# A change to a kernel

A Trainium2 kernel in raw Bass. Each change is traced through the code before it is run; then its result is given, and at the end why.

## The inputs

From the reference program:

~~~python
D_MODEL = 1024
BATCH = 1
SEQ = 512
DEPTH = 1
N_MEM = 256
HEAD_DIM = 64
ATTN_WIDTH = D_MODEL // 2
CONV_WIDTH = D_MODEL // 4
XATTN_WIDTH = D_MODEL // 4
N_ATTN_HEADS = ATTN_WIDTH // HEAD_DIM
N_XATTN_HEADS = 4
XATTN_HEAD_DIM = XATTN_WIDTH // N_XATTN_HEADS
MIX_WIDTH = ATTN_WIDTH + CONV_WIDTH + XATTN_WIDTH
IN_PROJ_WIDTH = 3 * ATTN_WIDTH + 3 * CONV_WIDTH + XATTN_WIDTH
DILATED_PATTERNS = ((128, 1), (512, 4), (2048, 16))
CONV_K = 3
D_FF = 4 * D_MODEL
ROPE_THETA = 10000.0
EPS = 1e-6
NEG_INF = -1e30
GRID_W = 64
CTX_LEN = 256
N_MOD = 6
MLA_V = 128
MLA_HEADS = D_MODEL // MLA_V
MLA_NOPE = 128
MLA_ROPE = 64
MLA_QK = MLA_NOPE + MLA_ROPE
MLA_Q_RANK = 3 * D_MODEL // 4
MLA_KV_RANK = D_MODEL // 4
MLA_WIDTH = MLA_HEADS * MLA_V
ROPE_BASE = 10000.0
Q_BLOCK = 128
HG_DK = 128
HG_HEADS = D_MODEL // HG_DK
HG_DV = D_MODEL // HG_HEADS
HG_FDIM = HG_HEADS * HG_DK
HG_WIDTH = HG_HEADS * HG_DV
HG_CHUNK = 64
N_EXPERTS = 32
TOP_K = 4
D_EXPERT = D_MODEL
def setup_inputs(seed=0):
    out = dict(first_inputs(seed))
    for name, value in second_inputs(seed + 1).items():
        if name != "x":
            out[name + "_2"] = value
    return out
def setup_inputs(seed=0):
    import zlib
    import numpy as np
    out = dict(_drawn_inputs(seed))
    spreads = {}
    factors = {'g_conv_out': 2.922,
     'g_xattn_out': 2.709,
     'ctx_2': 8.0,
     'c_ctx_2': 5.487,
     'b_mod_2': 4.014,
     'norm_mix_g_2': 8.0,
     'mla_q_norm_g_2': 8.0,
     'w_q_b_2': 5.348,
     'mla_kv_norm_g_2': 8.0,
     'hg_lb_logits_2': 8.0,
     'hg_norm_g_2': 8.0,
     'norm_ffn_g_2': 6.242,
     'b_router_2': 35.258,
     'b_gate_up_2': 55.432,
     'b_down_2': 200.0,
     'final_norm_g_2': 26.611}
    for name, (base, spread) in spreads.items():
        noise = np.random.default_rng([zlib.crc32(name.encode()), seed]).standard_normal(out[name].shape)
        drawn = base * np.exp(spread * noise) if base else spread * noise
        out[name] = jnp.asarray(drawn.astype(out[name].dtype))
    for name, factor in factors.items():
        out[name] = (out[name] * factor).astype(out[name].dtype)
    return out
~~~

## The kernel

This version passes the check below. Parts that the changes do not touch are left out, as marked.

~~~python
import numpy as np
import concourse.bass as bass
from concourse import mybir
from contextlib import ExitStack
P = 128
D = 1024
DC = D // P
T = 512
TT = T // P
M = 256
TA = T + M
AC = TA // P
DFF = 4096
HEADS1, DH1 = 8, 64
EPS = 1e-6
NEG = -1e30
SLOT = 2048
RING = 5
N_EXP, TOPK = 32, 4
N_BLOCKS = T * TOPK // P + N_EXP
N_ROWS = (N_BLOCKS + 1) * P
MT = 24
MC = 1024
LEVELS = 7
C_Q, C_KV, C_KR, C_HQ, C_ZF, C_ZB, C_V, C_G, C_P7, C_P8 = 0, 768, 1024, 1088, 2112, 3136, 4160, 5184, 6208, 7232
VECS = [("g_pre_mix", 8), ("g_mem", 8), ("conv_w", 6), ("g_attn_out", 4), ("g_conv_out", 2), ("g_xattn_out", 2),
# ... lines 27 to 29 left out
VEC_AT = {}
# ... lines 31 to 34 left out
N_VEC = _n
CONSTS = [("ident", P), ("ones", P), ("rot", P), ("band", T), ("levels", 15 * P // 4), ("reset", TA),
          ("inv_freq", 1), ("rot_sign", 1), ("axial_cos", T), ("axial_sin", T), ("tri", P), ("expert_no", N_EXP),
          ("block_no", N_BLOCKS), ("token_no", TT)]
CONST_AT = {}
# ... lines 40 to 43 left out
N_CONST = _n
def weight_tiles():
    out = []
    def cols(name, at, n, kc=DC, k0=0):
        out.append((name, k0, kc, [(at, n)], n))
# ... lines 49 to 75 left out
WT = weight_tiles()
NT = len(WT)
def build(nc, wt, xT, memT, ctxT, pos, vecs, consts, wr, br, wgu, bgu, wdn, bdn, out, hrows, tokof, yrows, blk_dram, dbg=None, stop=None):
    fp32, i32, u8 = mybir.dt.float32, mybir.dt.int32, mybir.dt.uint8
    ALU, ACT, AX = mybir.AluOpType, mybir.ActivationFunctionType, mybir.AxisListType
    F = ACT
    ctx = ExitStack()
    with ctx:
        def sb(name, cols, dt=fp32):
            return ctx.enter_context(nc.sbuf_tensor(name, [P, cols], dt))
        def sem(name):
            return ctx.enter_context(nc.semaphore(name))
        def v3(ap, n):
            return ap.rearrange("p (a b) -> p a b", a=n)
# ... lines 90 to 100 left out
        arena = sb("arena", 32000)
        G = ctx.enter_context(nc.psum_tensor("product_banks", [P, 2048], fp32))
        jb = [G[:, 512 * i:512 * i + 512] for i in range(4)]
        S = ctx.enter_context(nc.psum_tensor("score_banks", [P, 1024], fp32))
        PT = ctx.enter_context(nc.psum_tensor("turn_bank", [P, 512], fp32))
        PO = ctx.enter_context(nc.psum_tensor("out_bank", [P, 512], fp32))
        LB = [S[:, 0:512], S[:, 512:1024]]
        def const(name):
            k = dict(CONSTS)[name]
            return cst[:, CONST_AT[name]:CONST_AT[name] + k]
        def vcol(name, i=0, n=1):
            return vec[:, VEC_AT[name] + i:VEC_AT[name] + i + n]
# ... lines 113 to 115 left out
            def __init__(self, at=0):
                self.at = at
            def take(self, cols, n=None):
                a = arena[:, self.at:self.at + cols]
                self.at += cols
                assert self.at <= 32000, self.at
                return v3(a, n) if n else a
        A = Area()
# ... lines 124 to 141 left out
        A = Area(mark_h)
        mix_out = A.take(DC * T, DC)
        ffn = A.take(DFF // P * T, DFF // P)
        A = Area()
# ... lines 146 to 149 left out
        A = Area(mark2)
# ... lines 151 to 159 left out
        A = Area(mark2)
# ... lines 161 to 168 left out
        cum = A.take(2 * TA, 2)
        qq = A.take(T)
        dlt = A.take(2 * TA, 2)
        E = A.take(2 * TA, 2)
        X = A.take(2 * T, 2)
# ... lines 174 to 179 left out
        A = Area(mark2)
        mout2 = A.take(DC * T, DC)
        mw = arena[:, 0:MT * MC].rearrange("p (a b) -> p a b", a=MT)
        A = Area(MT * MC)
# ... lines 184 to 246 left out
        s_vec = sem("vector_step")
# ... lines 248 to 261 left out
        s_ec = sem("decay_exps")
# ... lines 263 to 267 left out
        s_d = sem("level_difference")
        s_e = sem("level_exps")
        s_x = sem("level_operand")
# ... lines 271 to 313 left out
        def tile_ap(t):
            _, _, kc, _, n = WT[t]
            s = t % RING
            return v3(ring[:, s * SLOT:s * SLOT + kc * n], kc)
# ... lines 318 to 320 left out
        def next_tile():
            state["tile"] += 1
            return state["tile"] - 1
        def pair(stage, groups, evacs):
            pairs.append((groups, evacs))
            stages.setdefault(stage, [len(pairs) - 1, len(pairs)])[1] = len(pairs)
# ... lines 327 to 340 left out
        def token_pair(stage, t, src, tiles, wcols, n, dst):
            groups, evacs = [], []
            for i, j in enumerate(tiles):
                w = tile_ap(t)
                mm = [(t, src[:, k, P * j:P * j + P], wcols(w, k)) for k in range(WT[t][2])]
                groups.append([(mm, P, 0, n)])
                evacs.append((dst[i], F.Copy, 1.0, 0.0, P, n))
            pair(stage, groups, evacs)
# ... lines 349 to 401 left out
        def head_part(t, part, src, width):
            w = tile_ap(t)
            return [([(t, w[:, k, P * part:P * part + P], src[:, k, 0:width]) for k in range(DC)], P, 0, width)]
        def head_values(t, tiles):
            w = tile_ap(t)
            return [([(t, ha[:, k, P * j:P * j + P], w[:, k, 0:P]) for k in range(DC)], P, P * i, P) for i, j in enumerate(tiles)]
# ... lines 408 to 410 left out
            def to(dst, func=F.Copy, cols=T):
                return (dst, func, 1.0, 0.0, P, cols)
# ... lines 413 to 428 left out
        def products_in(n):
            return sum(len(mm) for parts in pairs[n][0] for mm, _, _, _ in parts)
        def filled(stage, weights, i):
            a, b = stages[stage]
            total = sum(products_in(n) for n in range(a, b))
            done = total * sum(weights[:i + 1]) // sum(weights)
            n, left = a, done
            while n < b and products_in(n) <= left:
                left -= products_in(n)
                n += 1
            return done, n
        UNIT8, UNIT16, UNIT32 = [1] * 8, [1] * 16, [1] * 32
        HEAD_SLOTS = [18, 4, 13, 2] + [2] * 14 + [5]
        NORMS = [("pre_mix", x, 8, T), ("mem", mem, 8, M), ("attn", yatt, 4, T), ("conv", yconv, 2, T),
                 ("xattn", yxa, 2, T), ("post_mix", mix_out, 8, T), ("pre_mlp", x, 8, T), ("post_mlp", mix_out, 8, T),
                 ("mix2", x, 8, T), ("ctx", cx, 8, M), ("qin", qin, 6, T), ("ckv_lat", ckv, 2, T),
                 ("ckv_ctx", ckv[:, :, T:TA], 2, M)]
        NORMS += [(f"head{n}", osb.unsqueeze(1), 1, T) for n in range(8)]
        NORMS += [("ffn2", x, 8, T), ("final", x, 8, T)]
        NI = {n[0]: i for i, n in enumerate(NORMS)}
        chunk0 = [sum(n[2] for n in NORMS[:i]) for i in range(len(NORMS))]
        UNITS = []
# ... lines 451 to 458 left out
        U_X = len(UNITS)
# ... lines 460 to 465 left out
        U_M = len(UNITS)
# ... lines 467 to 479 left out
        ROPES = [(q1[:, c, :], cosT, sinT, P) for c in range(4)] + [(k1[:, c, :], cosT, sinT, P) for c in range(4)]
# ... lines 481 to 484 left out
        level_half = [P >> (i + 1) for i in range(LEVELS)]
        SEQ = [[4, 5, 0, 1, 2, 3], [5, 4, 3, 2, 1, 0]]
        tab_i = tab.bitcast(i32)
        desti_u = desti.bitcast(mybir.dt.uint32)
        NORM_FINAL = 13
        block = ctx.enter_context(nc.Block())
        @block.sync
        def _(sp):
# ... lines 493 to 501 left out
            if dbg is None:
# ... lines 503 to 510 left out
                def load_expert(e, b):
# ... lines 512 to 515 left out
                    for t in range(MT):
                        if b is not None:
                            sp.wait_ge(s_used, b * MT + (t + 1 - MT))
                        if t < 16:
                            k, hf = t % 8, t // 8
                            src = wgu[bass.ds(e, 1), P * k:P * k + P, MC * hf:MC * hf + MC]
                        else:
                            k = t - 16
                            src = wdn[bass.ds(e, 1), P * k:P * k + P, :]
                        sp.dma_start(mw[:, t, :], src.rearrange("a p n -> (a p) n")).then_inc(s_w[t], 16)
                load_expert(sp.value_load(tab_i[0:1, 0:1], min_val=0, max_val=N_EXP - 1), None)
                with sp.Fori(1, nb) as b:
                    load_expert(sp.value_load(tab_i[0:1, bass.ds(b, 1)], min_val=0, max_val=N_EXP - 1), b)
                sp.wait_ge(s_norm, NORM_FINAL)
                sp.dma_start(out, fin).then_inc(s_end, 16)
                sp.wait_ge(s_end, 16)
            if dbg is not None:
                sp.wait_ge(s_hg if stop == "hg" else s_res, 1 if stop == "x1" else 8 if stop == "hg" else 2)
                src = x if stop != "hg" else ymla
                sp.dma_start(dbg, src).then_inc(s_end, 16)
                sp.wait_ge(s_end, 16)
        @block.gpsimd
        def _(gp):
            gp.dma_start(ang.bitcast(i32), pos.partition_broadcast(P)).then_inc(s_pos, 16)
            gp.dma_start(mem, memT).then_inc(s_tok, 16)
            gp.memset(zeros, 0.0).then_inc(s_zero, 1)
            gp.wait_ge(s_zero, 1)
            gp.dma_start(tokof.rearrange("(p n) o -> p (n o)", p=P),
                         zeros.bitcast(i32)[:, 0:N_ROWS // P]).then_inc(s_yclear, 16)
            gp.wait_ge(s_res, 1)
            gp.dma_start(cx, ctxT).then_inc(s_tok, 16)
            if dbg is not None:
                return
            gp.wait_ge(s_hg, 8)
            gp.wait_ge(s_yclear, 16)
            gp.wait_ge(s_dest, 1)
            for i in range(TT):
                for k in range(TOPK):
                    j = TOPK * i + k
                    gp.indirect_dma_start(tokof, bass.IndirectOffsetOnAxis(desti_u[:, j:j + 1], 0),
                                          tokno.bitcast(i32)[:, i:i + 1], None).then_inc(s_scat, 16)
            gp.wait_ge(s_scat, 16 * TT * TOPK)
            gp.wait_ge(s_hst, 16 * TT)
            gp.wait_ge(s_tab, 1)
            nb = gp.value_load(tab_i[0:1, N_BLOCKS:N_BLOCKS + 1], min_val=T * TOPK // P, max_val=N_BLOCKS)
            gp.memset(held[0:1, :], 0.0).then_inc(s_held, 1)
            def hold_waits(n):
                gp.wait_ge(s_held, n)
                gp.tensor_tensor(held[0:1, :], zeros[0:1, 0:1], zeros[0:1, 0:1], ALU.add).then_inc(s_held, 1)
            def gather(row, count, holds=None):
                gp.dma_start(idx_in.bitcast(i32), tokof[bass.ds(row, P), :]).then_inc(s_tk, 16)
                gp.wait_ge(s_tk, count)
                if holds is not None:
                    hold_waits(holds)
                gp.indirect_dma_start(xg, None, hrows, bass.IndirectOffsetOnAxis(idx_in.bitcast(mybir.dt.uint32), 0)).then_inc(s_ga, 16)
            gather(0, 16)
            with gp.Fori(0, nb) as b:
                gp.wait_ge(s_brow, b * 32 + 32)
                gp.wait_ge(s_y, b + 1)
# ... lines 575 to 578 left out
                gather(b * P + P, b * 16 + 32, b * 2 + 2)
            gp.wait_ge(s_yst, nb * 16 + 32)
            for i in range(TT):
                for k in range(TOPK):
                    j = TOPK * i + k
                    if j == 0:
                        gp.wait_ge(s_used, nb * MT)
                        hold_waits(nb * 2 + 1)
                    if j >= 2:
                        gp.wait_ge(s_acc, j - 1)
# ... lines 589 to 591 left out
        def _(pe):
# ... lines 593 to 611 left out
            def products(stage):
                for _ in product_steps(stage):
                    pass
            class Filler:
                def __init__(self, stage, weights):
                    self.steps, self.stage, self.weights, self.done = product_steps(stage), stage, weights, 0
                def fill(self, i):
                    upto, _ = filled(self.stage, self.weights, i)
                    while self.done < upto:
                        next(self.steps)
                        self.done += 1
                    if i == len(self.weights) - 1:
                        next(self.steps, None)
            def norm(name):
                n = NI[name]
                _, _, nch, w = NORMS[n]
                for c in range(nch):
                    g = chunk0[n] + c
                    pe.wait_ge(s_sq, g + 1)
                    nc.tensor.matmul(PT[:, 0:w], ones, sq[:, g % 2, 0:w], start=(c == 0), stop=(c == nch - 1)).then_inc(s_mm, 1)
            def rope(r):
                buf, _, _, rows = ROPES[r]
                if r >= 2:
                    pe.wait_ge(s_rope, r - 1)
                pe.wait_ge(s_rot_in, 1)
                nc.tensor.matmul(LB[r % 2][0:rows, :], rot[0:rows, 0:rows], buf, start=True, stop=True).then_inc(s_rot, 1)
            def scores(u):
                U = UNITS[u]
                if u:
                    pe.wait_ge(s_exp, u)
                for grp in U["sc"]:
                    for i, (l, r, a, b) in enumerate(grp):
                        ins = nc.tensor.matmul(S[:, a:b], l, r, start=(i == 0), stop=(i == len(grp) - 1))
                ins.then_inc(s_sc, 1)
            def values(u):
                U = UNITS[u]
# ... lines 648 to 664 left out
            def attention(a, b, filler=None):
                scores(a)
                for u in range(a, b):
                    if u + 1 < b:
                        scores(u + 1)
                    if filler:
                        filler.fill(u - a)
                    values(u)
# ... lines 673 to 701 left out
            products("down")
            norm("post_mlp")
            if stop == "x1":
                return
            norm("mix2")
            norm("ctx")
            pe.wait_ge(s_norm, 8)
            products("in2")
            norm("qin")
            norm("ckv_lat")
            norm("ckv_ctx")
            pe.wait_ge(s_evac, stages["in2"][1])
            rope(8)
            pe.wait_ge(s_norm, 11)
            products("mla0")
            for g in range(4):
# ... lines 718 to 720 left out
                pe.wait_ge(s_rope, 11 + 2 * g)
                attention(U_M + 8 * g, U_M + 8 * g + 8, Filler(f"mla{g + 1}", UNIT8) if g < 3 else None)
            products("hg0")
            for n in range(8):
                m = n % 2
                filler = Filler(f"hg{n + 1}", HEAD_SLOTS) if n < 7 else None
                def fill(i):
                    if filler:
                        filler.fill(i)
                pe.wait_ge(s_evac, stages[f"hg{n}"][1])
                for d in range(2):
                    fill(2 * d)
                    if d == 0 and n:
                        norm(f"head{n - 1}")
                    pe.wait_ge(s_kd, 2 * n + d + 1)
                    for c in range(AC):
                        ins = nc.tensor.transpose(S[:, P * c:P * c + P], E[:, d, P * c:P * c + P], ident)
                    ins.then_inc(s_kt, 1)
                    fill(2 * d + 1)
                    pe.wait_ge(s_ktc, 2 * n + d + 1)
                    for j in range(5):
                        c = SEQ[d][j]
                        dst = PT[:, P * j:P * j + P] if j < 4 else LB[1][:, 256:384]
                        ins = nc.tensor.matmul(dst, kT[:, c, :], hv[:, c, P * m:P * m + P], start=True, stop=True)
                    ins.then_inc(s_ds, 1)
                    pe.wait_ge(s_st, 2 * n + d + 1)
                for L in range(15):
                    l = 15 * n + L
                    pe.wait_ge(s_x, l + 1)
                    if l >= 2:
                        pe.wait_ge(s_at, l - 1)
                    for c in range(TT):
                        cs_ = slice(P * c, P * c + P)
                        to = LB[L % 2][:, cs_]
                        if L < 14:
                            ins = nc.tensor.matmul(to, X[:, L % 2, cs_], X[:, L % 2, cs_], start=True, stop=True)
                        else:
                            nc.tensor.matmul(to, kk[:, 0, cs_], qq[:, cs_], start=True, stop=False)
                            ins = nc.tensor.matmul(to, kk[:, 1, cs_], qq[:, cs_], start=False, stop=True)
                    ins.then_inc(s_p, 1)
                    if L < 14:
                        fill(4 + L)
                pe.wait_ge(s_at, 15 * n + 15)
                for c in range(TT):
                    cs_ = slice(P * c, P * c + P)
                    nc.tensor.matmul(PO[:, cs_], St[:, 1 + c, :], qe[:, 0, cs_], start=True, stop=False)
                    nc.tensor.matmul(PO[:, cs_], St[:, 5 + 1 + (3 - c), :], qe[:, 1, cs_], start=False, stop=False)
                    ins = nc.tensor.matmul(PO[:, cs_], hv[:, c, P * m:P * m + P], At[:, cs_], start=False, stop=True)
                ins.then_inc(s_o, 1)
                fill(18)
            norm("head7")
            pe.wait_ge(s_hg, 8)
            products("out2")
            if dbg is not None:
                return
            norm("ffn2")
            pe.wait_ge(s_norm, 12)
            pe.wait_ge(s_route_w, 32)
            for i in range(TT):
                ts = slice(P * i, P * i + P)
# ... lines 781 to 799 left out
            pe.wait_ge(s_tab, 1)
            nb = pe.value_load(tab_i[0:1, N_BLOCKS:N_BLOCKS + 1], min_val=T * TOPK // P, max_val=N_BLOCKS)
            def turn(src, dst, signal):
                for c in range(4):
                    ins = nc.tensor.transpose(dst[:, P * c:P * c + P], src[:, P * c:P * c + P], ident)
                ins.then_inc(signal, 1)
# ... lines 806 to 809 left out
            with pe.Fori(0, nb) as b:
# ... lines 811 to 822 left out
                for k in range(DC):
# ... lines 824 to 838 left out
                    ins.then_inc(s_used, 1)
            pe.wait_ge(s_y, nb + 1)
            for i in range(TT):
                pe.wait_ge(s_acc, TOPK * i + TOPK)
# ... lines 843 to 849 left out
        def _(act):
            steps = [0]
            def link(ins):
                steps[0] += 1
                ins.then_inc(s_act, 1)
                act.wait_ge(s_act, steps[0])
            copied = [0]
            def evacuate(stage):
                evacuate_to(stages[stage][1])
            def evacuate_to(b):
                a, copied[0] = copied[0], b
                for n in range(a, b):
                    act.wait_ge(s_pair, n + 1)
                    for m, (dst, func, scale, bias, rows, cols) in enumerate(pairs[n][1]):
                        src = jb[2 * (n % 2) + m][0:rows, 0:cols]
                        if len(dst.shape) == 3:
                            src = v3(src, dst.shape[1])
                        ins = nc.scalar.activation(dst, src, func, bias=bias, scale=scale)
                    ins.then_inc(s_evac, 1)
            def norm_root(name):
                n = NI[name]
                w = NORMS[n][3]
                act.wait_ge(s_ms, n + 1)
                nc.scalar.activation(ms[:, 0:w], ms[:, 0:w], F.Sqrt).then_inc(s_rt, 1)
            def exps(u):
                U = UNITS[u]
                act.wait_ge(s_max, u + 1)
                src = masked[:, 0:U["nk"]] if U["mask"] is not None else S[:, 0:U["nk"]]
                scale = 1.0 if U["mask"] is not None else U["scale"]
                nc.scalar.activation(U["pr"][:, u % 2, 0:U["nk"]], src, F.Exp, bias=small[:, u % 2:u % 2 + 1], scale=scale,
                                     accum_out=small[:, 2 + u % 2:3 + u % 2]).then_inc(s_exp, 1)
            def attention(a, b, stage=None, weights=None):
                exps(a)
                for u in range(a, b):
                    U = UNITS[u]
# ... lines 885 to 887 left out
                    for g in range((nv + 3) // 4):
                        w = P * min(4, nv - 4 * g)
                        act.wait_ge(s_tr, turns0[u] + g + 1)
                        nc.scalar.activation(U["pt"][:, 512 * g:512 * g + w], PT[:, 0:w], F.Copy).then_inc(s_trc, 1)
                    if u + 1 < b:
                        exps(u + 1)
                    act.wait_ge(s_pv, u + 1)
                    nc.scalar.activation(U["dst"], PO[U["rows"], 0:P], F.Copy).then_inc(s_out, 1)
            act.wait_ge(s_zero, 1)
            for half in range(2):
                act.dma_start(yrows[:, 512 * half:512 * half + 512].rearrange("(p b) n -> p b n", p=P),
                              zeros.unsqueeze(1).broadcast_to([P, N_ROWS // P, 512])).then_inc(s_yst, 16)
            norm_root("pre_mix")
            norm_root("mem")
            act.wait_ge(s_ang, 1)
            nc.scalar.activation(sinT, trn, F.Sin).then_inc(s_sin, 1)
            act.wait_ge(s_ang, 2)
            nc.scalar.activation(cosT, ang, F.Sin).then_inc(s_sin, 1)
            act.wait_ge(s_silc, 1)
            nc.scalar.activation(small[:, 16:32], vcol("c_2", 0, 16), F.Sigmoid).then_inc(s_silc, 1)
            evacuate("in1")
# ... lines 909 to 916 left out
            evacuate("down")
            norm_root("post_mlp")
            if stop == "x1":
                return
            norm_root("mix2")
            norm_root("ctx")
            evacuate("in2")
            for n in ("qin", "ckv_lat", "ckv_ctx"):
                norm_root(n)
            evacuate("mla0")
            for g in range(4):
                attention(U_M + 8 * g, U_M + 8 * g + 8, f"mla{g + 1}" if g < 3 else None, UNIT8)
            act.wait_ge(s_lb, 1)
            nc.scalar.activation(small[:, 96:128], small[:, 96:128], F.Exp).then_inc(s_lbe, 1)
            evacuate("hg0")
            for n in range(8):
                m = n % 2
                def drain(i):
                    if n < 7:
                        if i == 0 and n:
                            act.wait_ge(s_hg, n)
                        evacuate_to(filled(f"hg{n + 1}", HEAD_SLOTS, i)[1])
                link(nc.scalar.activation(E[:, 0, 0:T], hq[:, m, :], F.Sigmoid))
                nc.scalar.activation(E[:, 1, 0:T], hg[:, m, :], F.Sigmoid).then_inc(s_sil, 1)
                for d in range(2):
                    act.wait_ge(s_f, 2 * n + d + 1)
                    link(nc.scalar.activation(lnA, lnA, F.Ln))
                    z = zs[:, 2 * d + m, :]
                    nc.scalar.activation(z, z, F.Ln).then_inc(s_ln, 1)
                    act.wait_ge(s_cum, 2 * n + d + 1)
                    link(nc.scalar.activation(E[:, d, :], dlt[:, d, :], F.Exp, scale=-1.0))
                    link(nc.scalar.activation(X[:, d, :], cum[:, d, 0:T], F.Exp))
                    ends = v3(cum[:, d, :], AC)[:, :, P - 1 if d == 0 else 0]
                    nc.scalar.activation(el[:, d, :], ends, F.Exp).then_inc(s_ec, 1)
                    if d == 0 and n:
                        norm_root(f"head{n - 1}")
                    drain(2 * d)
                    act.wait_ge(s_kt, 2 * n + d + 1)
                    nc.scalar.activation(kT.rearrange("p a b -> p (a b)"), S[:, 0:TA], F.Copy).then_inc(s_ktc, 1)
                    drain(2 * d + 1)
                for L in range(14):
                    l = 14 * n + L
                    act.wait_ge(s_d, l + 1)
                    hf = level_half[L % LEVELS]
                    fwd = L < LEVELS
                    dv = dlt[:, L % 2, 0:T].rearrange("p (b s) -> p b s", s=2 * hf)
                    ev = E[:, L % 2, 0:T].rearrange("p (b s) -> p b s", s=2 * hf)
                    up, lo = slice(hf, 2 * hf), slice(0, hf)
                    qh, kh = (up, lo) if fwd else (lo, up)
                    link(nc.scalar.activation(ev[:, :, qh], dv[:, :, qh], F.Exp))
                    nc.scalar.activation(ev[:, :, kh], dv[:, :, kh], F.Exp, scale=-1.0).then_inc(s_e, 1)
                    if L:
                        drain(3 + L)
                drain(17)
                act.wait_ge(s_o, n + 1)
                nc.scalar.activation(osb, PO[:, :], F.Copy).then_inc(s_osb, 1)
                drain(18)
            norm_root("head7")
            evacuate("out2")
            if dbg is not None:
                return
            norm_root("ffn2")
            act.wait_ge(s_top, 1)
            for i in range(TT):
                ins = nc.scalar.activation(prob[:, 4 * i:4 * i + 4], top8[:, i, 0:4], F.Exp, bias=small[:, 144 + i:145 + i],
                                           accum_out=small[:, 148 + i:149 + i])
            ins.then_inc(s_tope, 1)
            for i in range(TT):
                act.wait_ge(s_hT, i + 1)
                nc.scalar.activation(hr[:, i, :], S[:, :], F.Copy).then_inc(s_hc, 1)
            act.wait_ge(s_tab, 1)
            nb = act.value_load(tab_i[0:1, N_BLOCKS:N_BLOCKS + 1], min_val=T * TOPK // P, max_val=N_BLOCKS)
            def copy_turned(n, src, at, signal_in, signal, dst):
                act.wait_ge(signal_in, n)
                d = dst.rearrange("p a b -> p (a b)")[:, 512 * at:512 * at + 512]
                nc.scalar.activation(d, src[:, :], F.Copy).then_inc(signal, 1)
            copy_turned(1, PT, 0, s_xtp, s_xtc, xTb)
            copy_turned(2, PT, 1, s_xtp, s_xtc, xTb)
            with act.Fori(0, nb) as b:
                act.wait_ge(s_glu, b * 2 + 1)
                nc.scalar.activation(sig, glu, F.Sigmoid, scale=1.702).then_inc(s_sig, 1)
                copy_turned(b * 2 + 1, PT, 0, s_atp, s_atc, aT)
                act.wait_ge(s_glu, b * 2 + 2)
                nc.scalar.activation(sig, glu, F.Sigmoid, scale=1.702).then_inc(s_sig, 1)
                copy_turned(b * 2 + 2, PO, 1, s_atp, s_atc, aT)
                copy_turned(b * 2 + 3, PT, 0, s_xtp, s_xtc, xTb)
                copy_turned(b * 2 + 4, PT, 1, s_xtp, s_xtc, xTb)
                act.wait_ge(s_y, b + 2)
                act.dma_start(yrows[bass.ds(b * P, P), :], yb).then_inc(s_yst, 16)
            for i in range(TT):
                act.wait_ge(s_tT, i + 1)
                nc.scalar.activation(yT[:, :, P * i:P * i + P], v3(S[:, :], DC), F.Copy).then_inc(s_tTc, 1)
            norm_root("final")
        @block.vector
        def _(dve):
            steps = [0]
            V = nc.vector
            def link(ins):
                steps[0] += 1
                ins.then_inc(s_vec, 1)
                dve.wait_ge(s_vec, steps[0])
            def norm_stats(name, dim=None):
                n = NI[name]
                _, src, nch, w = NORMS[n]
                for c in range(nch):
                    g = chunk0[n] + c
                    if g >= 2:
                        dve.wait_ge(s_mm, g - 1)
                    V.tensor_tensor(sq[:, g % 2, 0:w], src[:, c, 0:w], src[:, c, 0:w], ALU.mult).then_inc(s_sq, 1)
                dve.wait_ge(s_mm, chunk0[n] + nch)
                V.tensor_scalar(ms[:, 0:w], PT[:, 0:w], 1.0 / (P * nch), EPS, ALU.mult, ALU.add).then_inc(s_ms, 1)
                dve.wait_ge(s_rt, n + 1)
                link(V.reciprocal(rstd[:, 0:w], ms[:, 0:w]))
            def norm_apply(name, dst, gain):
                _, src, nch, w = NORMS[NI[name]]
                for c in range(nch):
                    ins = V.scalar_tensor_tensor(dst[:, c, 0:w], src[:, c, 0:w], gain(c), rstd[:, 0:w], ALU.mult, ALU.mult)
                ins.then_inc(s_norm, 1)
            def norm(name, dst, vname):
                norm_stats(name)
                norm_apply(name, dst, lambda c: vcol(vname, c))
            def rope(r):
                buf, co, si, rows = ROPES[r]
                dve.wait_ge(s_rot, r + 1)
                if r:
                    dve.wait_ge(s_rope, r)
                t = tmp2 if r >= 8 else ang
                link(V.tensor_tensor(t[0:rows, :], LB[r % 2][0:rows, :], si, ALU.mult))
                link(V.tensor_tensor(buf, buf, co, ALU.mult))
                V.tensor_tensor(buf, buf, t[0:rows, :], ALU.add).then_inc(s_rope, 1)
            def maxes(u):
                U = UNITS[u]
                dve.wait_ge(s_sc, u + 1)
                nk = U["nk"]
                nm = small[:, u % 2:u % 2 + 1]
                if U["mask"] is not None:
                    link(V.scalar_tensor_tensor(masked[:, 0:nk], S[:, 0:nk], U["scale"], U["mask"], ALU.mult, ALU.add))
                    link(V.tensor_reduce(nm, masked[:, 0:nk], AX.X, ALU.max))
                    V.tensor_scalar(nm, nm, -1.0, None, ALU.mult).then_inc(s_max, 1)
                else:
                    link(V.tensor_reduce(nm, S[:, 0:nk], AX.X, ALU.max))
                    V.tensor_scalar(nm, nm, -U["scale"], None, ALU.mult).then_inc(s_max, 1)
            def attention(a, b):
                maxes(a)
                for u in range(a, b):
                    U = UNITS[u]
                    dve.wait_ge(s_exp, u + 1)
                    link(V.reciprocal(small[:, 4:5], small[:, 2 + u % 2:3 + u % 2]))
                    pr = U["pr"][:, u % 2, 0:U["nk"]]
                    V.tensor_scalar(pr, pr, small[:, 4:5], None, ALU.mult).then_inc(s_prob, 1)
                    if u + 1 < b:
                        maxes(u + 1)
# ... lines 1069 to 1083 left out
            PI = 3.1415925
# ... lines 1085 to 1116 left out
            def add_normed(name, gain):
                norm_stats(name)
                _, src, nch, w = NORMS[NI[name]]
                for c in range(nch):
                    link(V.scalar_tensor_tensor(src[:, c, :], src[:, c, :], gain(c), rstd[:, :], ALU.mult, ALU.mult))
                    link(V.tensor_tensor(x[:, c, :], x[:, c, :], src[:, c, :], ALU.add))
# ... lines 1123 to 1136 left out
            def modulated(name, dst, j, shift, who):
                norm_stats(name)
                _, src, nch, w = NORMS[NI[name]]
                for c in range(nch):
                    link(V.scalar_tensor_tensor(dst[:, c, 0:w], src[:, c, 0:w], gm[:, j, c:c + 1], rstd[:, 0:w], ALU.mult, ALU.mult))
                    ins = V.tensor_scalar(dst[:, c, 0:w], dst[:, c, 0:w], modv[:, 8 * shift + c, who:who + 1], None, ALU.add)
                    if c < nch - 1:
                        link(ins)
                ins.then_inc(s_norm, 1)
# ... lines 1146 to 1163 left out
            link(V.tensor_tensor(lbe[:, :, 0, :], lbv[:, :, 0, :], lb, ALU.subtract))
            V.tensor_tensor(lbe[:, :, 1, :], lbv[:, :, 1, :], lb, ALU.subtract).then_inc(s_lb, 1)
            dve.wait_ge(s_lbe, 1)
            link(V.tensor_tensor(olb, lbe[:, :, 0, :], lbe[:, :, 1, :], ALU.add))
            link(V.reciprocal(olb, olb))
            link(V.tensor_tensor(lb, lbe[:, :, 0, :], olb, ALU.mult))
            link(V.tensor_scalar(olb, lb, -1.0, 1.0, ALU.mult, ALU.add))
            def merge(n):
                m = n % 2
                dve.wait_ge(s_osb, n + 1)
                norm_stats(f"head{n}")
                link(V.scalar_tensor_tensor(osb, osb, vcol("hg_norm_g_2"), rstd[:, :], ALU.mult, ALU.mult))
                link(V.tensor_tensor(osb, osb, hg[:, m, :], ALU.mult))
                link(V.tensor_tensor(osb, osb, s8[:, m, :], ALU.mult))
                link(V.tensor_tensor(ymla[:, n, :], ymla[:, n, :], s7[:, m, :], ALU.mult))
                V.tensor_tensor(ymla[:, n, :], ymla[:, n, :], osb, ALU.add).then_inc(s_hg, 1)
            for n in range(8):
# ... lines 1181 to 1185 left out
                    for d in range(2):
# ... lines 1187 to 1192 left out
                        link(V.tensor_tensor(z, z, lnA, ALU.add))
                        cd = cum[:, d, :]
                        if d == 0:
                            link(V.tensor_tensor_scan(cd, const("reset"), z, 0.0, ALU.mult, ALU.add))
                        else:
                            link(V.tensor_tensor_scan(cd[:, ::-1], const("reset"), z[:, ::-1], 0.0, ALU.mult, ALU.add))
                        c3 = v3(cd, AC)
                        far = c3[:, :, P - 1:P] if d == 0 else c3[:, :, 0:1]
                        V.tensor_tensor(v3(dlt[:, d, :], AC), c3, far.broadcast_to([P, AC, P]), ALU.subtract).then_inc(s_cum, 1)
                        dve.wait_ge(s_ec, 2 * n + d + 1)
                        link(V.tensor_tensor(qe[:, d, :], qq, X[:, d, :], ALU.mult))
                        V.tensor_tensor(E[:, d, :], E[:, d, :], kk[:, d, :], ALU.mult).then_inc(s_kd, 1)
                        if d == 0 and n:
                            merge(n - 1)
                        dve.wait_ge(s_ds, 2 * n + d + 1)
                        link(V.tensor_copy(St[:, 5 * d, :], PT[:, 0:P]))
                        for j in range(1, 5):
                            src = PT[:, P * j:P * j + P] if j < 4 else LB[1][:, 256:384]
                            c = SEQ[d][j]
                            ins = V.scalar_tensor_tensor(St[:, 5 * d + j, :], St[:, 5 * d + j - 1, :], el[:, d, c:c + 1], src,
                                                         ALU.mult, ALU.add)
                            if j < 4:
                                link(ins)
                        ins.then_inc(s_st, 1)
                    def views(a, hf):
                        return a.rearrange("p (b s) -> p b s", s=2 * hf)
                    def difference(L):
                        hf, d = level_half[L % LEVELS], L // LEVELS
                        c3 = views(cum[:, d, 0:T], hf)
                        ref = c3[:, :, hf - 1:hf] if d == 0 else c3[:, :, hf:hf + 1]
                        nb = T // (2 * hf)
                        V.tensor_tensor(views(dlt[:, L % 2, 0:T], hf), c3, ref.broadcast_to([P, nb, 2 * hf]),
                                        ALU.subtract).then_inc(s_d, 1)
                    def gather(L):
                        dve.wait_ge(s_p, 15 * n + L + 1)
                        if 15 * n + L:
                            dve.wait_ge(s_at, 15 * n + L)
                        mk = level_masks[:, L:L + 1, :].broadcast_to([P, TT, P])
                        V.copy_predicated(v3(At, TT), mk, v3(LB[L % 2], TT)).then_inc(s_at, 1)
                    difference(0)
                    for L in range(14):
                        if L < 13:
                            if L >= 1:
                                pass
                            difference(L + 1)
                        dve.wait_ge(s_e, 14 * n + L + 1)
                        hf, d = level_half[L % LEVELS], L // LEVELS
                        up, lo = slice(hf, 2 * hf), slice(0, hf)
                        qh, kh = (up, lo) if d == 0 else (lo, up)
                        ev, xv = views(E[:, L % 2, 0:T], hf), views(X[:, L % 2, :], hf)
                        link(V.tensor_tensor(xv[:, :, qh], ev[:, :, qh], views(qq, hf)[:, :, qh], ALU.mult))
                        V.tensor_tensor(xv[:, :, kh], ev[:, :, kh], views(kk[:, d, 0:T], hf)[:, :, kh], ALU.mult).then_inc(s_x, 1)
                        if L >= 1:
                            gather(L - 1)
                    V.memset(small[:, 8:9], 0.0).then_inc(s_x, 1)
                    gather(13)
                    gather(14)
            merge(7)
            dve.wait_ge(s_evac, stages["out2"][1])
            for c in range(DC):
                ins = V.scalar_tensor_tensor(x[:, c, :], mout2[:, c, :], modv[:, 16 + c, 0:1], x[:, c, :], ALU.mult, ALU.add)
                if c < DC - 1:
                    link(ins)
            ins.then_inc(s_res, 1)
            if dbg is not None:
                return
            dve.wait_ge(s_res, 2)
# ... lines 1260 to 1267 left out
            hot3 = hot.rearrange("p (a e) -> p a e", e=N_EXP)
            en = const("expert_no").unsqueeze(1).broadcast_to([P, 16, N_EXP])
            i3 = idxf.rearrange("p a b -> p (a b)").unsqueeze(2).broadcast_to([P, 16, N_EXP])
            link(V.tensor_tensor(hot3, en, i3, ALU.is_equal))
            V.tensor_reduce(member, hot.rearrange("p (i k e) -> p i e k", i=TT, k=TOPK), AX.X, ALU.add).then_inc(s_mem, 1)
# ... lines 1273 to 1279 left out
            link(V.tensor_tensor_scan(block_end, ones[:, 0:N_EXP], blocks_of, 0.0, ALU.mult, ALU.add))
            link(V.tensor_tensor(first_row, block_end, blocks_of, ALU.subtract))
            link(V.tensor_scalar(first_row, first_row, float(P), None, ALU.mult))
            link(V.tensor_tensor(rank, v3(PO[:, 128:128 + TT * N_EXP], TT), first_row.unsqueeze(1).broadcast_to([P, TT, N_EXP]), ALU.add))
            for i in range(TT):
                a = hot2.rearrange("p (i k e) -> p i k e", i=TT, k=TOPK)[:, i]
# ... lines 1286 to 1298 left out
            LOOP_STEPS = 5
# ... lines 1300 to 1302 left out
                def step(ins):
                    done[0] += 1
                    ins.then_inc(s_vl, 1)
                    dve.wait_ge(s_vl, b * LOOP_STEPS + done[0])
# ... lines 1307 to 1339 left out
def constants():
    c = np.zeros((P, N_CONST), np.float32)
    def put(name, a):
        c[:, CONST_AT[name]:CONST_AT[name] + dict(CONSTS)[name]] = a
# ... lines 1344 to 1357 left out
        hf = P >> (i + 1)
# ... lines 1359 to 1366 left out
    put("inv_freq", np.tile(inv.astype(np.float32), 4)[:, None])
    row, col = np.repeat(np.arange(T // 64), 64).astype(np.float32), np.tile(np.arange(64), T // 64).astype(np.float32)
    ax = np.float32(10000.0) ** (-np.arange(16, dtype=np.float32) / np.float32(16))
    a = np.concatenate([row[:, None] * ax, col[:, None] * ax], axis=1).T
    put("axial_cos", np.tile(np.cos(a), (4, 1)))
    put("axial_sin", np.tile(np.sin(a), (4, 1)))
# ... lines 1373 to 1378 left out
    def fm(a):
        a = np.asarray(a)
        return np.ascontiguousarray(a.T.reshape(-1, P, a.shape[0]).transpose(1, 0, 2))
# ... lines 1382 to 1401 left out
ORDER = ["wt", "xT", "memT", "ctxT", "pos", "vecs", "consts", "wr", "br", "wgu", "bgu", "wdn", "bdn"]
DEBUG = None
def kernel(**inputs):
# ... lines 1405 to 1408 left out
    args = [nc.dram_tensor(f"in_{k}", arrays[f"in_{k}"].shape, mybir.dt.from_np(arrays[f"in_{k}"].dtype),
                           kind="ExternalInput").ap() for k in ORDER]
    f32, i32 = mybir.dt.float32, mybir.dt.int32
    out = nc.dram_tensor("outT", (P, DC, T), f32, kind="ExternalOutput").ap()
    hrows = nc.dram_tensor("h_rows", (T, D), f32).ap()
    tokof = nc.dram_tensor("token_of_row", (N_ROWS, 1), i32).ap()
    yrows = nc.dram_tensor("y_rows", (N_ROWS, D), f32).ap()
    blk = nc.dram_tensor("block_table", (1, 64), i32).ap()
# ... lines 1417 to 1424 left out
~~~

## The check

Each version is built for the chip and then run in the instruction-level simulator with its race detector on. The run must end, and the outputs must be finite and agree with the reference within bounds. A version can fail by a data race, a semaphore race, a deadlock, NaN or inf, wrong values, a read of memory that it has not written, or a refusal by the build. The simulator fills memory that was never written with NaN and refuses most reads of bytes that still belong to an earlier tile.

## Change 1, to the kernel above

~~~diff
--- before.py
+++ after.py
@@ -544,6 +544,17 @@
                          zeros.bitcast(i32)[:, 0:N_ROWS // P]).then_inc(s_yclear, 16)
             gp.wait_ge(s_res, 1)
             gp.dma_start(cx, ctxT).then_inc(s_tok, 16)
+            for n in range(8):
+                gp.wait_ge(s_ec, 2 * n + 2)
+                for L in range(14):
+                    hf, d = level_half[L % LEVELS], L // LEVELS
+                    nb = T // (2 * hf)
+                    if L >= 2:
+                        gp.wait_ge(s_e, 14 * n + L - 1)
+                    c3 = cum[:, d, 0:T].rearrange("p (b s) -> p b s", s=2 * hf)
+                    ref = c3[:, :, hf - 1:hf] if d == 0 else c3[:, :, hf:hf + 1]
+                    gp.tensor_tensor(dlt[:, L % 2, 0:T].rearrange("p (b s) -> p b s", s=2 * hf), c3,
+                                     ref.broadcast_to([P, nb, 2 * hf]), ALU.subtract).then_inc(s_d, 1)
             if dbg is not None:
                 return
             gp.wait_ge(s_hg, 8)
@@ -1216,25 +1227,13 @@
                         ins.then_inc(s_st, 1)
                     def views(a, hf):
                         return a.rearrange("p (b s) -> p b s", s=2 * hf)
-                    def difference(L):
-                        hf, d = level_half[L % LEVELS], L // LEVELS
-                        c3 = views(cum[:, d, 0:T], hf)
-                        ref = c3[:, :, hf - 1:hf] if d == 0 else c3[:, :, hf:hf + 1]
-                        nb = T // (2 * hf)
-                        V.tensor_tensor(views(dlt[:, L % 2, 0:T], hf), c3, ref.broadcast_to([P, nb, 2 * hf]),
-                                        ALU.subtract).then_inc(s_d, 1)
                     def gather(L):
                         dve.wait_ge(s_p, 15 * n + L + 1)
                         if 15 * n + L:
                             dve.wait_ge(s_at, 15 * n + L)
                         mk = level_masks[:, L:L + 1, :].broadcast_to([P, TT, P])
                         V.copy_predicated(v3(At, TT), mk, v3(LB[L % 2], TT)).then_inc(s_at, 1)
-                    difference(0)
                     for L in range(14):
-                        if L < 13:
-                            if L >= 1:
-                                pass
-                            difference(L + 1)
                         dve.wait_ge(s_e, 14 * n + L + 1)
                         hf, d = level_half[L % LEVELS], L // LEVELS
                         up, lo = slice(hf, 2 * hf), slice(0, hf)
~~~

### Trace

1. The diff, hunk by hunk.
 - Hunk 1 (gpsimd): adds a loop over 8 heads and 14 levels. It waits on `s_ec` and `s_e`, reads `cum[:, d, 0:T]`, writes `dlt[:, L % 2, 0:T]` and increments `s_d`. It sits after the `cx` DMA and before `gp.wait_ge(s_hg, 8)`.
 - - Hunk 2 (vector): removes `difference(L)`, with its call `difference(0)` before the level loop and `difference(L + 1)` at the top of each trip but the last. `gather` and the two X multiplies stay. No wait is removed, but the vector engine no longer increments `s_d`.

2. Operands of the added instruction. `cum` and `dlt` are `A.take(2 * TA, 2)`, slices of `arena`, which is SBUF made by `sb`, so the Trainium skill's ban on GpSimd touching PSUM is not met. At L=0, hf=64 and nb=4, so c3 is [128, 4, 128]; `ref` is [128, 4, 1], broadcast to [128, 4, 128]. At L=6, hf=1, nb=256, shape [128, 256, 2]. At L=7, d=1 and `ref` is `c3[:, :, 64:65]`. These match the removed code. `level_half` and `LEVELS` are defined outside the blocks. Legal on the printed lines.

3. Is `cum` written before GpSimd reads it? The scan into `cd` is linked, and the following subtract into `dlt` increments `s_cum`. ScalarE does `act.wait_ge(s_cum, 2 * n + d + 1)`, then its exps, then `.then_inc(s_ec, 1)`. For n=0 GpSimd waits `s_ec >= 2`, which is met only after d=1; for n=7 it waits 16. Both halves of `cum` are ordered by way of ScalarE.

4. Is `dlt` free at L=0 and L=1? Its earlier reader is `link(nc.scalar.activation(E[:, d, :], dlt[:, d, :], F.Exp, scale=-1.0))`. The link means that read has completed before the `s_ec` increment. Closed for both halves.

5. Is `dlt` free at L>=2? GpSimd waits `s_e >= 14 * n + L - 1`. At n=0, L=2 that is 1, the increment of ScalarE's level 0, whose first exp is linked and whose second carries `s_e`. At L=13 it is 12, given by level 11. At n=7, L=13 it is 110, again level 11 (98+11+1). The slot's last reader is done each time.

6. Do the vector writes of the next head to `cum` and `dlt` overtake GpSimd? In head n the vector engine waits `s_e >= 14 * n + 14` at L=13. ScalarE produced that after `act.wait_ge(s_d, 14 * n + 14)`, which GpSimd's L=13 instruction gives. So that read of `cum` and write of `dlt` precede the next head's scan. This closes through `s_d` and then `s_e`.

7. Counts and cycles. `s_d` gets 14 per head, 112 in all, now from GpSimd only; ScalarE waits l+1 up to 112. `s_e` and `s_ec` still come from ScalarE alone. GpSimd's wait for head n is met by ScalarE before its level loop. ScalarE's wait for level L needs GpSimd's difference L, which needs only ScalarE's level L-2. GpSimd's next work begins with `gp.wait_ge(s_hg, 8)`, so nothing printed needs it earlier. No cycle appears.

8. What did the moved increment also say? Formerly `difference(L + 1)` stood in the vector queue after trip L-1's multiplies. The multiply `V.tensor_tensor(xv[:, :, qh], ev[:, :, qh], ...)` reads `E[:, L % 2]`, and so does the `kh` one. ScalarE at level L writes `E[:, L % 2, 0:T]`, the slot of level L-2, after only `act.wait_ge(s_d, l + 1)`. In the old code the `s_d` for level 2 came from trip 1 of the vector stream, behind trip 0's reads of `E[:, 0]`; the Trainium skill calls the VectorE queue strict FIFO. So `s_d` also carried the release of the E slot. Does the new `s_d` carry it?

9. By hand, n=7.
 - ScalarE level 0 writes E[0] and gives `s_e` = 99. Level 1 writes E[1] and gives 100.
 - GpSimd L=2 waits `s_e >= 14*7 + 2 - 1 = 99`, computes, and gives `s_d` = 101.
 - ScalarE level 2 waits `s_d >= 101`, then writes E[0].
 - The vector engine, woken at `s_e >= 99`, runs the `qh` multiply on E[0], then the `kh` multiply, which increments `s_x`.
 Neither GpSimd nor ScalarE waits on `s_x` or `s_vec` here. The vector reads of E[0] and ScalarE's second write of E[0] share the predecessor `s_e` = 99 and have no order after it.

10. Could `drain` supply the order? Its body is guarded by `if n < 7:`, so for head 7 it emits nothing. ScalarE's level loop then has only the `s_d` wait and its own `s_act` links. For heads 0 to 6, drain after level 1 is `drain(4)`, waiting for pairs filled through slot 4. The tensor engine fills slot 4 after `pe.wait_ge(s_x, l + 1)` for level 0, so a pair ending inside that slot would order level 2's write. Weight 2 of 70 may or may not finish a pair, and `product_steps` is left out. Head 7 does not depend on that.

11. The middle and last trips of head 7. Level 8 writes E[0] after `s_d` = 107; GpSimd L=8 needed `s_e >= 105`, ScalarE's level 6. The vector reads at trip 6 wait `s_e >= 105`: again only a common start. Before trip 6's reads the vector engine must also pass trip 5's `gather(4)`, which waits on `s_p` from the tensor engine, so it can lag well behind. Level 13 writes E[1] after GpSimd's wait for 110 (level 11), with trip 11's reads just as unordered. ScalarE can run ahead through all 14 levels.

12. Other ordering that rested on the vector queue. X is rewritten at trip L after `gather(L - 2)` in trip L-1 waited on `s_p` for level L-2, so the tensor engine's reads of X are finished; unchanged. E at the next head's start is guarded by ScalarE's `act.wait_ge(s_o, n + 1)`, which follows `s_at` = 15n+15 and all the multiplies. Both are intact.

13. Weighing. The added reads and writes of `cum` and `dlt` are ordered, operands are legal and counts agree. The one fault is the lost release of E: ScalarE's level L write against the vector engine's level L-2 reads. It is present on every schedule for head 7 as a missing order, and possible earlier where no pair ends in the slot. Overwritten values would also be wrong, but the race detector should report the unordered accesses first. The forecast is a data race on `E`.

Verdict before the run: it fails with a data race (chance of passing: 4 in 100).

### Result

The version failed with a data race.

~~~text
RaceCondition: Single-core race (core 0)
READ(arena) without proper synchronization with prior op WRITE(arena) which is Activation instruction #482, but this READ is only synchronized with Activation instructions through #479.
Prior Instruction I-7274 : ACT Activation wait:S[level_difference]>=3 out=[dt.float32@arena_set+24848:[[32000, 128], [32, 16], [1, 16]]] in=[dt.float32@arena_set+23312:[[32000, 128], [32, 16], [1, 16]], 0, 1, 0] func=ActivationFunctionType.Exp  update:S[scalar_step]++1
Current Instruction I-9507 : DVE TensorTensor wait:S[level_exps]>=1 out=[dt.float32@arena_set+26432:[[32000, 128], [128, 4], [1, 64]]] in=[dt.float32@arena_set+24896:[[32000, 128], [128, 4], [1, 64]], dt.float32@arena_set+22848:[[32000, 128], [128, 4], [1, 64]]] op=AluOpType.mult  update:S[vector_step]++1
~~~

## Trying a fix

Steps 8 and 9 found it. ACT #482, wait `level_difference` >= 3, is level 2's write of E[0] (base 24832, plus 16); the DVE read at 24896 is trip 0's `qh` multiply, already in head 0. GpSimd must pass on `s_x` of level L-2 before giving `s_d`.

~~~diff
--- before.py
+++ after.py
@@ -552,4 +552,5 @@
                     if L >= 2:
                         gp.wait_ge(s_e, 14 * n + L - 1)
+                        gp.wait_ge(s_x, 15 * n + L - 1)
                     c3 = cum[:, d, 0:T].rearrange("p (b s) -> p b s", s=2 * hf)
                     ref = c3[:, :, hf - 1:hf] if d == 0 else c3[:, :, hf:hf + 1]
~~~

`s_x` gets 15 per head, so 15n+L-1 is level L-2's `kh` multiply, behind the linked `qh` one. `s_d` then orders both E reads before ScalarE's write. That multiply needs only `s_e` of level L-2 and earlier gathers, less than the old queue order needed, so no cycle arises. Levels 0 and 1 follow `s_kt`. What remains is a hidden fault in left-out lines or in the change's earlier first `s_d`. Chance of passing: 88 in 100.

The patched version passed the check.

The run confirms that the added `s_x` wait orders both E reads before ScalarE's reuse in all heads; the patched version was not run on a chip. It cures the fault, and the subtractions stay on GpSimd. "GpSimd must pass on `s_x`" is too strong: ScalarE could wait itself before its Exp. As placed, the wait gives up overlap of difference L with level L-2's multiplies, though `dlt` is already free.

## Why change 1 failed

The rule, two engines' accesses to the same bytes, one of them a write, with no semaphore path between them, comes from the message. Before the change `difference(L + 1)` stood on the vector queue behind trip L-1's multiplies, so its `s_d` increment also released the E slot that ScalarE writes at level L+1.

The Trainium skill's architecture page calls unsynchronised concurrent access a real hazard, so a chip could multiply overwritten exponentials; not run.

The trace in hindsight. The trace's forecast was right. Step 8 decided it by asking what else the moved `s_d` increment had carried; step 9 traced the missing E release with counts that recount correctly (99, 100, 101). Step 10 rested on left-out `product_steps` and left open whether `drain(4)` orders head 0; the message settles that it did not. The trace argued from head 7, and the checker met the same fault in head 0. The patched version passed, with no second fault behind this one in the check.

To carry over. When an instruction and its semaphore increment move to another engine, list every buffer the old queue position also released to the waiter, here `E` as well as `dlt`, and find a wait that still orders each reuse.
